# Low halves of sixteen U blocks in the sparse layer made by an accumulating DMA instead of the vector engine, with the ones-fill schedule moved to free the staging space

A Trainium2 kernel in raw Bass, reviewed for correctness before it was run.

## The reference

~~~python
import jax, jax.numpy as jnp
from jax import lax
import numpy as np
D_MODEL = 1024
BATCH = 1
SEQ = 256
DEPTH = 2
RET_HEADS = 8
RET_DK = 64
RET_DV = D_MODEL // RET_HEADS
RET_CHUNK = 128
RET_ROPE_BASE = 10000.0
ATT_HD = 64
ATT_HEADS = D_MODEL // ATT_HD
ATT_KV_HEADS = 4
WINDOW = 128
ATT_BLOCK = 128
ROPE_DIMS = ATT_HD // 4
ROPE_THETA = 500000.0
PEER_HEADS = 8
PEER_NKEYS = 128
PEER_EXPERTS = PEER_NKEYS * PEER_NKEYS
PEER_QDIM = 256
PEER_TOPK = 16
PEER_CHUNK = 128
EPS = 1e-6
NEG_INF = -1e30
kernel_name = "hybrid_retention_swa_peer_adaln"
def rmsnorm(x, g):
    xf = x.astype(jnp.float32)
    y = xf * lax.rsqrt(jnp.mean(xf * xf, axis=-1, keepdims=True) + EPS)
    return (y * g.astype(jnp.float32)).astype(x.dtype)
def rotary(t, positions, n_rot, base):
    half = n_rot // 2
    inv = jnp.power(base, -jnp.arange(half, dtype=jnp.float32) * (2.0 / n_rot))
    ang = positions.astype(jnp.float32)[..., None] * inv
    cos = jnp.cos(ang)[:, :, None, :].astype(t.dtype)
    sin = jnp.sin(ang)[:, :, None, :].astype(t.dtype)
    t1 = t[..., :half]
    t2 = t[..., half:n_rot]
    rot = jnp.concatenate([t1 * cos - t2 * sin, t2 * cos + t1 * sin], axis=-1)
    if n_rot == t.shape[-1]:
        return rot
    return jnp.concatenate([rot, t[..., n_rot:]], axis=-1)
def retention(q, k, v):
    B, S, H, dk = q.shape
    dv = v.shape[-1]
    C = RET_CHUNK
    N = S // C
    dt = q.dtype
    k = k * (dk ** -0.5)
    qc = q.reshape(B, N, C, H, dk)
    kc = k.reshape(B, N, C, H, dk)
    vc = v.reshape(B, N, C, H, dv)
    log_g = jnp.log(1.0 - jnp.power(2.0, -5.0 - jnp.arange(H, dtype=jnp.float32)))
    idx = jnp.arange(C, dtype=jnp.float32)
    diff = idx[:, None] - idx[None, :]
    decay = jnp.where(diff >= 0, jnp.exp(log_g[:, None, None] * jnp.maximum(diff, 0.0)), 0.0)
    scores = jnp.einsum('bnchd,bnmhd->bnhcm', qc, kc) * decay.astype(dt)
    inner = jnp.einsum('bnhcm,bnmhe->bnche', scores, vc)
    k_w = jnp.exp(log_g[:, None] * (C - 1.0 - idx)[None, :]).astype(dt)
    kv = jnp.einsum('bnmhd,bnmhe,hm->nbhde', kc, vc, k_w)
    chunk_decay = jnp.exp(log_g * C).astype(kv.dtype)[:, None, None]
    def step(state, kv_i):
        return state * chunk_decay + kv_i, state
    _, prev = lax.scan(step, jnp.zeros((B, H, dk, dv), kv.dtype), kv)
    q_w = jnp.exp(log_g[:, None] * (idx + 1.0)[None, :]).astype(dt)
    cross = jnp.einsum('bnchd,nbhde,hc->bnche', qc, prev, q_w)
    return (inner + cross).reshape(B, S, H, dv)
def head_groupnorm(o, g):
    B, S, H, dv = o.shape
    of = o.astype(jnp.float32)
    mu = jnp.mean(of, axis=-1, keepdims=True)
    var = jnp.mean(jnp.square(of - mu), axis=-1, keepdims=True)
    y = ((of - mu) * lax.rsqrt(var + EPS)).reshape(B, S, H * dv)
    return (y * g.astype(jnp.float32)).astype(o.dtype)
def sliding_window_attention(q, k, v, sinks):
    B, S, HQ, Dh = q.shape
    HKV = k.shape[2]
    G = HQ // HKV
    L = ATT_BLOCK
    N = S // L
    qb = (q * (Dh ** -0.5)).reshape(B, N, L, HKV, G, Dh)
    kb = k.reshape(B, N, L, HKV, Dh)
    vb = v.reshape(B, N, L, HKV, Dh)
    def with_prev(t):
        prev = jnp.concatenate([jnp.zeros_like(t[:, :1]), t[:, :-1]], axis=1)
        return jnp.concatenate([prev, t], axis=2)
    kk = with_prev(kb)
    vv = with_prev(vb)
    s = jnp.einsum('bnqhgd,bnkhd->bnhgqk', qb, kk).astype(jnp.float32)
    qi = jnp.arange(L)[:, None]
    ki = jnp.arange(2 * L)[None, :]
    rel = qi + L - ki
    kpos = jnp.arange(N)[:, None, None] * L - L + ki[None]
    valid = (rel >= 0)[None] & (rel < WINDOW)[None] & (kpos >= 0)
    s = jnp.where(valid[None, :, None, None], s, NEG_INF)
    sink = sinks.astype(jnp.float32).reshape(1, 1, HKV, G, 1, 1)
    m = jnp.maximum(jnp.max(s, axis=-1, keepdims=True), sink)
    p = jnp.exp(s - m)
    p = p / (jnp.sum(p, axis=-1, keepdims=True) + jnp.exp(sink - m))
    o = jnp.einsum('bnhgqk,bnkhd->bnqhgd', p.astype(v.dtype), vv)
    return o.reshape(B, S, HQ * Dh)
def token_mixer(h, positions, w_in, ret_gn_g, sinks, w_out):
    B, S, _ = h.shape
    widths = (RET_HEADS * RET_DK, RET_HEADS * RET_DK, RET_HEADS * RET_DV, RET_HEADS * RET_DV,
              ATT_HEADS * ATT_HD, ATT_KV_HEADS * ATT_HD, ATT_KV_HEADS * ATT_HD, D_MODEL, D_MODEL)
    cuts = [int(c) for c in np.cumsum(widths)[:-1]]
    proj = h @ w_in
    rq, rk, rv, rg, aq, ak, av, gate_a, gate_b = jnp.split(proj, cuts, axis=-1)
    rq = rotary(rq.reshape(B, S, RET_HEADS, RET_DK), positions, RET_DK, RET_ROPE_BASE)
    rk = rotary(rk.reshape(B, S, RET_HEADS, RET_DK), positions, RET_DK, RET_ROPE_BASE)
    ro = retention(rq, rk, rv.reshape(B, S, RET_HEADS, RET_DV))
    ya = head_groupnorm(ro, ret_gn_g) * jax.nn.silu(rg)
    aq = rotary(aq.reshape(B, S, ATT_HEADS, ATT_HD), positions, ROPE_DIMS, ROPE_THETA)
    ak = rotary(ak.reshape(B, S, ATT_KV_HEADS, ATT_HD), positions, ROPE_DIMS, ROPE_THETA)
    yb = sliding_window_attention(aq, ak, av.reshape(B, S, ATT_KV_HEADS, ATT_HD), sinks)
    merged = jax.nn.sigmoid(gate_a) * ya + jax.nn.sigmoid(gate_b) * yb
    return merged @ w_out
def peer(h, wq, k1, k2, u, v):
    B, S, D = h.shape
    H, K, half = PEER_HEADS, PEER_TOPK, PEER_QDIM // 2
    q = (h @ wq).reshape(B, S, H, PEER_QDIM)
    s1 = jnp.einsum('bshd,hnd->bshn', q[..., :half], k1).astype(jnp.float32)
    s2 = jnp.einsum('bshd,hnd->bshn', q[..., half:], k2).astype(jnp.float32)
    v1, i1 = lax.top_k(s1, K)
    v2, i2 = lax.top_k(s2, K)
    cand = (v1[..., :, None] + v2[..., None, :]).reshape(B, S, H, K * K)
    cand_idx = (i1[..., :, None] * PEER_NKEYS + i2[..., None, :]).reshape(B, S, H, K * K)
    top_s, pos = lax.top_k(cand, K)
    experts = jnp.take_along_axis(cand_idx, pos, axis=-1)
    gates = jax.nn.softmax(top_s, axis=-1).astype(h.dtype)
    n_chunk = (B * S) // PEER_CHUNK
    hx = h.reshape(n_chunk, PEER_CHUNK, D)
    ex = experts.reshape(n_chunk, PEER_CHUNK, H * K)
    gx = gates.reshape(n_chunk, PEER_CHUNK, H * K)
    def one_chunk(args):
        xc, ec, gc = args
        act = jax.nn.gelu(jnp.einsum('td,tkd->tk', xc, u[ec]), approximate=False)
        return jnp.einsum('tk,tkd->td', act * gc, v[ec])
    y = lax.map(one_chunk, (hx, ex, gx))
    return y.reshape(B, S, D)
def setup_inputs(seed: int = 0) -> dict:
    key = jax.random.key(seed)
    ks = jax.random.split(key, 18)
    D = D_MODEL
    in_w = 2 * RET_HEADS * RET_DK + 2 * RET_HEADS * RET_DV + ATT_HEADS * ATT_HD + 2 * ATT_KV_HEADS * ATT_HD + 2 * D
    nrm = jax.random.normal
    x = nrm(ks[0], (BATCH, SEQ, D), jnp.float32)
    c = nrm(ks[1], (BATCH, D), jnp.float32)
    positions = (jnp.arange(SEQ, dtype=jnp.int32)[None, :]
                 + jax.random.randint(ks[2], (BATCH, 1), 0, 1024, dtype=jnp.int32))
    ada_w = nrm(ks[3], (DEPTH, D, 6 * D), jnp.float32) * (0.2 * D ** -0.5)
    ada_b = nrm(ks[4], (DEPTH, 6 * D), jnp.float32) * 0.1
    norm1_g = 1.0 + 0.05 * nrm(ks[5], (DEPTH, D), jnp.float32)
    norm2_g = 1.0 + 0.05 * nrm(ks[6], (DEPTH, D), jnp.float32)
    w_in = nrm(ks[7], (DEPTH, D, in_w), jnp.float32) * D ** -0.5
    ret_gn_g = 1.0 + 0.05 * nrm(ks[8], (DEPTH, RET_HEADS * RET_DV), jnp.float32)
    sinks = 0.5 * nrm(ks[9], (DEPTH, ATT_HEADS), jnp.float32)
    w_out = nrm(ks[10], (DEPTH, D, D), jnp.float32) * D ** -0.5
    peer_wq = nrm(ks[11], (DEPTH, D, PEER_HEADS * PEER_QDIM), jnp.float32) * D ** -0.5
    peer_k1 = nrm(ks[12], (DEPTH, PEER_HEADS, PEER_NKEYS, PEER_QDIM // 2), jnp.float32) * (PEER_QDIM // 2) ** -0.5
    peer_k2 = nrm(ks[13], (DEPTH, PEER_HEADS, PEER_NKEYS, PEER_QDIM // 2), jnp.float32) * (PEER_QDIM // 2) ** -0.5
    peer_u = nrm(ks[14], (DEPTH, PEER_EXPERTS, D), jnp.float32) * D ** -0.5
    peer_v = nrm(ks[15], (DEPTH, PEER_EXPERTS, D), jnp.float32) * PEER_HEADS ** -0.5
    final_g = 1.0 + 0.05 * nrm(ks[16], (D,), jnp.float32)
    return {"x": x, "c": c, "positions": positions, "ada_w": ada_w, "ada_b": ada_b,
            "norm1_g": norm1_g, "norm2_g": norm2_g, "w_in": w_in, "ret_gn_g": ret_gn_g,
            "sinks": sinks, "w_out": w_out, "peer_wq": peer_wq, "peer_k1": peer_k1,
            "peer_k2": peer_k2, "peer_u": peer_u, "peer_v": peer_v, "final_g": final_g}
def reference(x, c, positions, ada_w, ada_b, norm1_g, norm2_g, w_in, ret_gn_g, sinks, w_out,
              peer_wq, peer_k1, peer_k2, peer_u, peer_v, final_g):
    cond = jax.nn.silu(c)
    for l in range(DEPTH):
        mod = cond @ ada_w[l] + ada_b[l]
        sh1, sc1, g1, sh2, sc2, g2 = jnp.split(mod, 6, axis=-1)
        h = rmsnorm(x, norm1_g[l]) * (1.0 + sc1[:, None]) + sh1[:, None]
        x = x + g1[:, None] * token_mixer(h, positions, w_in[l], ret_gn_g[l], sinks[l], w_out[l])
        h = rmsnorm(x, norm2_g[l]) * (1.0 + sc2[:, None]) + sh2[:, None]
        x = x + g2[:, None] * peer(h, peer_wq[l], peer_k1[l], peer_k2[l], peer_u[l], peer_v[l])
    return rmsnorm(x, final_g)
_drawn_inputs = setup_inputs
def setup_inputs(seed=0):
    import zlib
    import numpy as np
    out = dict(_drawn_inputs(seed))
    spreads = {}
    factors = {'norm1_g': 5.647, 'norm2_g': 5.557, 'ret_gn_g': 8.0, 'sinks': 32.762}
    for name, (base, spread) in spreads.items():
        noise = np.random.default_rng([zlib.crc32(name.encode()), seed]).standard_normal(out[name].shape)
        drawn = base * np.exp(spread * noise) if base else spread * noise
        out[name] = __import__('jax').numpy.asarray(drawn.astype(out[name].dtype))
    for name, factor in factors.items():
        out[name] = (out[name] * factor).astype(out[name].dtype)
    return out
~~~

## The kernel before

This version passed the check below.

Parts that the change does not touch are left out, as marked.

~~~python
from contextlib import ExitStack
import concourse.bass as bass
import concourse.mybir as mybir
import numpy as np
F32 = mybir.dt.float32
F32R = mybir.dt.float32r
F16 = mybir.dt.float16
I32 = mybir.dt.int32
U32 = mybir.dt.uint32
ALU = mybir.AluOpType
ACT = mybir.ActivationFunctionType
AX_X = mybir.AxisListType.X
ds = bass.ds
P = 128
D = 1024
SEQ = 256
DEPTH = 2
EPS = 1e-6
KC = D // P
TB = SEQ // P
RH, RDK, RDV = 8, 64, 128
AH, AKV, AHD = 16, 4, 64
ATT_SCALE = AHD ** -0.5
RSTD_FACTOR = -0.5 / D
LOW_AT = 4
PH, NKEYS, TOPK = 8, 128, 16
UNITS = TB * PH
REMOVED = -3.0e38
C_RQ, C_RK, C_RV, C_AQ, C_AK, C_AV, C_GB, C_GA, C_RG = 0, 4, 8, 16, 24, 26, 28, 36, 44
V_HALF = 512
N_WIN = 52
N_ROT = 9
GA_RAW = 41
N_WOUT, N_WQ, N_U, N_V = KC, 2 * PH, NKEYS, NKEYS
B_WIN = 0
B_WOUT = B_WIN + N_WIN
B_WQ = B_WOUT + N_WOUT
B_U = B_WQ + N_WQ
B_V = B_U + N_U
N_TOKEN = C_AQ - C_RV + C_GB - C_AV
E_WIN = N_WIN - N_TOKEN
E_WQ, E_U, E_ALL = E_WIN, E_WIN + N_WQ, E_WIN + N_WQ + N_U
N_BLOCKS = B_V + N_V
RING = 4
LONG = 16
N_MOD = 6 * KC
SH1, SC1, G1, SH2, SC2, G2 = range(0, N_MOD, KC)
MOD_FIRST = 2 * KC
MOD_GROUP = 4
MOD_V = G2
MOD_AT = (5, 7, 9, 11, 12, 13, 14, 16, 18, 19, 21, 23, 25, 27, 42, 43, 47, 49, 51, 52, 53, 54, 55, 56)
PE_GROUP = 2
MOD_WIN = MOD_V - MOD_FIRST
assert len(MOD_AT) == MOD_WIN
V_COPIES = 5
SWAPS = 4
BATCH = 8
N_GATE = SEQ // BATCH
POOL_TOK, ACT_TOK = 3, 4
GATE_SCALE = 1024.0
N_SPARSE = 32
SPARSE_LAYERS = (1,)
N_PICK = PH * TOPK
SP_GROUPS = P // N_SPARSE
SP_STEPS = N_PICK // SP_GROUPS
SP_SLOTS = 4
SPREAD_AT = 19
TOK_SPREAD_AT = 4
TOK_AT = 7
DOT_FIRST, MIX_FIRST, SP_SUM_AT = 2, 61, 120
SP_ACT_AT = 60
N_NARROW = 6
W_PJ = 0
W_DS = W_PJ + N_WIN * SEQ
DW = SEQ + P
W_PT0 = W_DS
W_HF = W_DS + RH * DW
W_SQ = W_HF + KC * SEQ
W_JUNK = W_SQ
W_ROT = W_SQ + 1024
W_DECAY = W_SQ + KC * SEQ
W_S0 = W_DECAY
W_PT1 = W_DECAY
W_TRIG = W_DECAY + RH * DW
W_MASK = W_TRIG + 4 * SEQ
W_VTOK = W_MASK + 2 * P
VW = D + AKV * AHD
W_S1 = W_VTOK + TB * VW
assert W_PT1 + AH * 2 * P == W_MASK and W_S1 + AH * 2 * P <= NKEYS * SEQ
W_QT = 0
W_KT = W_DECAY
W_SCORE = 28672
UNIT_BLOCKS = 5
Q_FIRST = 7
N_EARLY = N_WQ - Q_FIRST
N_U1 = UNIT_BLOCKS * UNITS - N_EARLY
TURN_AT = N_U1 + 2
G_FIRST = N_U1 + 5
FILL_AT = (N_U1 - 3, N_U1 - 2, N_U1 + 1, N_U1 + 2, N_U1 + 3)
M_PROD = N_U1 + 6
N_PROD = N_U - M_PROD
def wide(l, m):
    return l > 0 and (2 <= m < C_RV or C_AQ <= m < C_AV or C_GB <= m < GA_RAW)
def evicted(m):
    if m >= B_WQ:
        return E_WQ + m - B_WQ
    return m - (C_AQ - C_RV) * (m >= C_AQ) - (C_GB - C_AV) * (m >= C_GB)
def score_heads(j):
    h = 8 * (j // 4) + 4 * (j % 2) + 2 * (j // 2 % 2)
    return h, h + 1
def unit_at(i):
    pair, half, one = i // 4, i // 2 % 2, i % 2
    return PH * half + 2 * pair + one, 2 * pair + half
def sparse(l):
    return l in SPARSE_LAYERS
def dense_tokens(l):
    return SEQ - N_SPARSE if sparse(l) else SEQ
def n_gate(l):
    return dense_tokens(l) // BATCH
def gates_before(l):
    return sum(n_gate(a) for a in range(l))
def gate_after(l, b):
    return G_FIRST + b * 50 // n_gate(l)
def dot_at(j):
    return DOT_FIRST + 57 * j // (SP_STEPS - 1)
def mix_at(j):
    return MIX_FIRST + 57 * j // (SP_STEPS - 1)
K_ID, K_ONE, K_IOTA = 0, 128, 256
K_FR, K_FA, K_EPS = 384, 385, 386
K_SEL = 388
K_ALL = K_SEL + N_SPARSE
V_N1, V_N2, V_GN, V_FIN = 0, 16, 32, 48
V_ADAB = 56
V_SINK = V_ADAB + DEPTH * N_MOD
V_C = V_SINK + DEPTH * AH
V_ALL = V_C + KC
TWO_PI_1 = 6.28125
TWO_PI_2 = float(np.float32(2 * np.pi - 6.28125))
TWO_PI_3 = float(np.float32(2 * np.pi - 6.28125 - np.float64(np.float32(2 * np.pi - 6.28125))))
MAGIC = 12582912.0
PI_SAFE = 3.1415925
def ge(eng, sem, value):
    if isinstance(value, int) and value <= 0:
        return
    eng.wait_ge(sem, value)
class Steps:
# ... lines 147 to 164 left out
def build(nc, x, c, positions, consts, decay, mask, vectors, ada, win, wout, wq, keys, u, v, u_rows, out):
    ctx = ExitStack()
    with ctx:
        def sb(name, shape, dt=F32):
            return ctx.enter_context(nc.sbuf_tensor(name, shape, dt))
        def sem(name):
            return ctx.enter_context(nc.semaphore(name))
# ... lines 172 to 199 left out
        ps = ctx.enter_context(nc.psum_tensor("ps", [P, 8, 512], F32))
        trig_dram = nc.dram_tensor("trig_scratch", [P, 4 * SEQ], F32, kind="Internal").ap()
# ... lines 202 to 227 left out
        ro = words(W_PJ + C_RV * SEQ, RH, SEQ)
        mod_first = words(W_PJ, MOD_FIRST, D)
        qt = words(W_QT, 2 * PH, SEQ)
        kt = words(W_KT, 2 * PH, NKEYS)
        score = words(W_SCORE, UNITS, 2 * NKEYS)
        stage_w = hot2[:].rearrange("p s b n -> p (s b n)")
        res = hot1[:].rearrange("p s b n -> p (s b n)")[:, 0:3 * UNITS * TOPK].rearrange(
            "p (a u k) -> p a u k", a=3, u=UNITS)
        hot1h = hot1[:].rearrange("p s b n -> p (s b n)").bitcast(F16)[:, 0:2 * BATCH * NKEYS].rearrange(
            "p (s b n) -> p s b n", s=2, b=BATCH)
        hot2h = hot2[:].rearrange("p s b n -> p (s b n)").bitcast(F16).rearrange(
            "p (s b n c) -> p s b c n", s=2, b=BATCH, c=2)
        gate16 = rt[:, 2, :].bitcast(F16).rearrange("p (t c) -> p c t", c=2)
        acts = words(0, NKEYS, SEQ)
        mixed = words(0, D)
        rows_in = [t[:].rearrange("p s b n -> p (s b n)")[:, D * a:D * (a + 1)] for t in (hot1, hot2) for a in range(2)]
        u_flat = u_rows
        v_flat = v.rearrange("l m p d -> (l m p) d")
        rot_tmp = words(W_ROT, 2, 2, SEQ)
        rs = words(W_VTOK, 3, SEQ)
        tw = words(W_HF, 8, SEQ)
        sig = words(W_S1, D)
        turned_at = words(W_S1 + D, 2, SEQ)
        raw_in = [sem(f"raw_in{s}") for s in range(RING)]
        hi_ready, lo_ready, block_done, out_taken = map(sem, ("hi_ready", "lo_ready", "block_done", "out_taken"))
        small_in, vec_in, x_in, c_in, pos_in = map(sem, ("small_in", "vec_in", "x_in", "c_in", "pos_in"))
        act_step, vec_step, unit_step = map(sem, ("act_step", "vec_step", "unit_step"))
        sig_c, cond_ready, angles, trig_made, trig_out, trig_in = map(sem, (
            "sig_c", "cond_ready", "angles", "trig_made", "trig_out", "trig_in"))
        mod_in0 = [sem(f"mod_in0{s}") for s in range(MOD_FIRST)]
        scale_in = [sem(f"scale_in{g}") for g in range(MOD_FIRST // MOD_GROUP)]
# ... lines 259 to 262 left out
        keys_in = sem("keys_in")
        x_ready, sq_ready, ssq_ready, root_ready, scaled_x, hhi_ready, h_ready = map(sem, (
            "x_ready", "sq_ready", "ssq_ready", "root_ready", "scaled_x", "hhi_ready", "h_ready"))
        wide_copied = sem("wide_copied")
        swap_in = [sem(f"swap_in{s}") for s in range(2)]
        sin_done, rotated, v_copied = map(sem, ("sin_done", "rotated", "v_copied"))
        ret_scored, ret_decayed, ret_out, ret_copied = map(sem, ("ret_scored", "ret_decayed", "ret_out", "ret_copied"))
        gn_shift = sem("gn_shift")
        gn_mean, gn_sq, gn_std, gn_normed, gn_turned, gn_scaled, gates_in = map(sem, (
            "gn_mean", "gn_sq", "gn_std", "gn_normed", "gn_turned", "gn_scaled", "gates_in"))
        att_taken, mix_done = map(sem, ("att_taken", "mix_done"))
        att_scored, att_max, att_exp, att_prob, att_turned, att_copied, att_out = map(sem, (
            "att_scored", "att_max", "att_exp", "att_prob", "att_turned", "att_copied", "att_out"))
        att_masked = sem("att_masked")
        merged, mhi_ready, mlo_ready = map(sem, ("merged", "mhi_ready", "mlo_ready"))
        score_ready, score_copied = map(sem, ("score_ready", "score_copied"))
        shifted, exped, gates_ready, choice_turned, choices_ready = map(sem, (
            "shifted", "exped", "gates_ready", "choice_turned", "choices_ready"))
        hot1_ready, hot2_pool, hot2_act, hot2_dve, gate_mat, gate_used = map(sem, (
            "hot1_ready", "hot2_pool", "hot2_act", "hot2_dve", "gate_mat", "gate_used"))
        ones_ready, score_used, producted = map(sem, ("ones_ready", "score_used", "producted"))
        phi_ready, plo_ready = map(sem, ("phi_ready", "plo_ready"))
        y_done, y_copied, y_turned, y_low = map(sem, ("y_done", "y_copied", "y_turned", "y_low"))
        ident_ready, picks_ready, picks_spread = map(sem, ("ident_ready", "picks_ready", "picks_spread"))
        tok_turned, tok_copied, row_used, sp_gelu, sp_weighed = map(sem, (
            "tok_turned", "tok_copied", "row_used", "sp_gelu", "sp_weighed"))
        tok_spread = sem("tok_spread")
        row_in = [sem(f"row_in{a}") for a in range(SP_SLOTS)]
        result, stored = map(sem, ("result", "stored"))
        EV = E_ALL
        bank = lambda b: ps[:, b, :]
        E, M, Y = (0, 1), (2, 3), (4, 5, 6, 7)
        YC = (1, 0, 2, 3, 4, 5, 6, 7)
        block = ctx.enter_context(nc.Block())
        @block.sync
        def _(sp):
            def load(src, i, j, base, l):
                n = base + RING * i + j
                ge(sp, lo_ready, n - RING + 1)
                sp.dma_start(raw[:, j, :], src(l, RING * i + j)).then_inc(raw_in[j], 16)
            ada_all = ada.rearrange("l n p d -> (l n) p d")
            def mod_load(n, s, used):
                ge(sp, mod_used, used)
                sp.dma_start(mod_ring1[:, s, :], ada_all[n]).then_inc(mod_in1[s], 16)
            def swap(l, g):
                c, half = (2 * g, RDK // 2) if g < 4 else (C_AQ + 2 * (g - 4), AHD // 8)
                ge(sp, rotated, N_ROT * l + g - 1)
                sp.wait_ge(out_taken, l * EV + evicted(c + 1) + 1)
                for at in (0, half, RDK, RDK + half):
# ... lines 312 to 342 left out
            for l in range(DEPTH):
                base = l * N_BLOCKS
                for q, (count, src) in enumerate(srcs):
# ... lines 346 to 374 left out
                    if q == 4 and l + 1 < DEPTH:
                        def both(i):
                            for j in range(RING):
                                load(src, i, j, base, l)
                                if j % 2:
                                    mod_load(MOD_V + 2 * i + j // 2, j // 2, MOD_V + 2 * i + j // 2 - 1)
                        for j in range(RING):
                            load(src, 0, j, base, l)
                        sp.wait_ge(gate_used, gates_before(l + 1))
                        for s in range(2):
                            mod_load(MOD_V + s, s, 0)
                        n_both = (DEPTH * N_MOD - MOD_V) // 2
                        with sp.Fori(1, n_both) as i:
                            both(i)
                        first = n_both
                    if q == 3 and sparse(l):
                        with sp.Fori(first, TOK_SPREAD_AT) as i:
                            for j in range(RING):
                                load(src, i, j, base, l)
                        sp.wait_ge(tok_copied, 2)
                        for g in range(SP_GROUPS - 1):
                            sp.dma_start(h_tok[N_SPARSE * g:N_SPARSE * (g + 1), :], h_tok[P - N_SPARSE:P, :]).then_inc(tok_spread, 16)
                        with sp.Fori(TOK_SPREAD_AT, SPREAD_AT) as i:
                            for j in range(RING):
                                load(src, i, j, base, l)
                        sp.wait_ge(picks_ready, 1)
                        for g in range(SP_GROUPS):
                            sp.dma_start(spread[N_SPARSE * g:N_SPARSE * (g + 1)],
                                         picked[P - N_SPARSE:P, :, SP_STEPS * g:SP_STEPS * (g + 1)]).then_inc(picks_spread, 16)
                        first = SPREAD_AT
                    if first < count // RING:
                        with sp.Fori(first, count // RING) as i:
                            for j in range(RING):
                                load(src, i, j, base, l)
                    if q == 1:
                        sp.wait_ge(att_out, TB * (l + 1))
                        sp.dma_start(words(W_KT, 2 * PH * NKEYS), keys[l]).then_inc(keys_in, 16)
                    base += count
            for k in range(0, KC, 2):
                sp.wait_ge(result, k + 2)
                sp.dma_start(out[:, k:k + 2, :], hf[:, k:k + 2, :]).then_inc(stored, 16)
            sp.wait_ge(stored, 16 * (KC // 2))
        @block.gpsimd
        def _(pool):
            for l in range(DEPTH):
                pool.wait_ge(choices_ready, 2 * (l + 1))
                pool.wait_ge(gates_ready, l + 1)
                def hot(i, first=False):
                    for s in range(2):
                        b = 2 * i + s
                        if not first:
                            pool.wait_ge(gate_mat, gates_before(l) + b - 1)
                        for t in range(POOL_TOK):
                            col = ds(b * BATCH + t, 1)
                            last = nc.gpsimd.tensor_scalar(hot2[:, s, t, :], iota, rt[:, 1, col], rt[:, 2, col],
                                                           ALU.is_equal, ALU.mult)
                        last.then_inc(hot2_pool, 1)
                for i in range(n_gate(l) // 2):
                    hot(i, i == 0)
                if sparse(l):
                    pool.wait_ge(picks_spread, 16 * SP_GROUPS)
                    pool.wait_ge(gate_mat, gates_before(l + 1))
                    for j in range(2 * SP_STEPS):
                        if j >= SP_SLOTS:
                            pool.wait_ge(row_used, j - SP_SLOTS + 1)
                        k = j % SP_STEPS
                        nc.gpsimd.indirect_dma_start(
# ... lines 442 to 444 left out
        def _(act):
            st = Steps(act, act_step)
            def round_hi(n, j):
                act.wait_ge(raw_in[j], (n - j) * (16 // RING) + 16)
                ge(act, block_done, n - 1)
                nc.scalar.copy(w_hi[:, j % 2, :], raw[:, j, :]).then_inc(hi_ready, 1)
            def take(n, dst, func, j):
                act.wait_ge(block_done, n + 1)
# ... lines 453 to 470 left out
            def root(q):
                act.wait_ge(ssq_ready, q + 1)
                nc.scalar.activation(rs[:, 0, :], bank(E[1])[:, 0:SEQ], ACT.Abs_reciprocal_sqrt, bias=eps,
                                     scale=1.0 / D).then_inc(root_ready, 1)
            def norm(q, sh, n):
                l = q // 2
# ... lines 477 to 487 left out
            for l in range(DEPTH):
                norm(2 * l, SH1, l * N_BLOCKS)
                def copy_v(f):
                    act.wait_ge(block_done, l * N_BLOCKS + C_RV + 4 * (f + 1))
                    for t in range(TB):
                        nc.scalar.copy(vtok[:, t, V_HALF * f:V_HALF * (f + 1)], bank((E, M)[f][t])).then_inc(v_copied, 1)
                def copy_av():
                    act.wait_ge(block_done, l * N_BLOCKS + C_GB)
                    nc.scalar.copy(vtok[:, :, D:VW], bank(M[1]).rearrange("p (t n) -> p t n", t=TB)).then_inc(v_copied, 1)
                def copy_ret(g):
                    act.wait_ge(ret_out, 4 * l + g + 1)
# ... lines 499 to 534 left out
                def copy_p(b, g):
# ... lines 536 to 539 left out
                    else:
                        o = p_t[1][:, 2 * g:2 * g + 2, :, :]
                        i_ = bank(M[g % 2]).rearrange("p (h k n) -> p h k n", h=2, k=2)
                    nc.scalar.copy(o, i_).then_inc(att_copied, 1)
                def merged_hi(g):
                    act.wait_ge(merged, 4 * l + g + 1)
                    o = h_hi[:, 2 * g:2 * g + 2, :] if g else p_hi[:]
                    nc.scalar.copy(o, hf[:, 2 * g:2 * g + 2, :]).then_inc(mhi_ready, 1)
                for m in range(N_WIN):
                    n = l * N_BLOCKS + m
                    round_hi(n + 2, (m + 2) % RING)
                    func = ACT.Copy if m < GA_RAW else ACT.Sigmoid if m < C_RG else ACT.Silu
                    if wide(l, m):
                        act.wait_ge(block_done, n + 1)
                        nc.scalar.copy(pj[:, m:m + 1, :], bank(E[m % 2])[:, SEQ:2 * SEQ]).then_inc(wide_copied, 1)
                    elif not (C_RV <= m < C_AQ or C_AV <= m < C_GB):
                        if wide(l, m - 1):
# ... lines 557 to 571 left out
                    if m == 23:
                        nc.scalar.activation(moment[:, 3, :], moment[:, 2, :], ACT.Sqrt, bias=eps,
                                             scale=1.0 / RDV).then_inc(gn_std, 1)
                    if 25 <= m < 29:
                        normed(m - 25)
# ... lines 577 to 620 left out
                def fill(g):
                    lo, hi = M_PROD + 4 * g, min(M_PROD + 4 * g + 4, N_U)
                    nc.scalar.copy(acts[:, lo:hi, :].rearrange("p m (h t) -> p (m h) t", h=2),
                                   ones.unsqueeze(1).broadcast_to([P, 2 * (hi - lo), P])).then_inc(ones_ready, 1)
                def hot(b):
                    if b >= 2:
                        act.wait_ge(gate_mat, gates_before(l) + b - 1)
                    for t in range(ACT_TOK):
                        o = hot2[:, b % 2, POOL_TOK + t, :]
                        col = b * BATCH + POOL_TOK + t
                        nc.scalar.activation(o, iota, ACT.Square, bias=rt[:, 1, col:col + 1], scale=-1.0).then_inc(act_step, 1)
                        st.n += 1
                    st.wait()
                    for t in range(ACT_TOK):
                        o = hot2[:, b % 2, POOL_TOK + t, :]
                        col = b * BATCH + POOL_TOK + t
                        last = nc.scalar.activation(o, o, ACT.Relu, bias=rt[:, 2, col:col + 1],
                                                    scale=neg[:, b, t:t + 1])
                    last.then_inc(hot2_act, 1)
                def round_p(m, s):
                    nc.scalar.copy(p_hi[:, s, 0:nd], acts[:, ds(m, 1), 0:nd].rearrange("p a t -> p (a t)")
                                   ).then_inc(phi_ready, 1)
                nd = dense_tokens(l)
                n_fill = (N_PROD + 3) // 4
                early = (28672 // SEQ - M_PROD) // 4
                assert n_fill - early == len(FILL_AT)
                nc.scalar.activation(small[:, 0, 3, 0:1], eps, ACT.Gelu)
                for m in range(N_U):
                    n = l * N_BLOCKS + B_U + m
                    for b in range(n_gate(l)):
                        if gate_after(l, b) - 1 == m:
                            if b == 0:
                                act.wait_ge(choices_ready, 2 * (l + 1))
                            hot(b)
                    if m == N_U - 1:
                        act.wait_ge(gate_used, gates_before(l + 1))
                        for s in range(2):
                            round_p(s, s)
                    round_hi(n + 2, (n + 2) % RING)
                    act.wait_ge(block_done, n + 1)
                    if m < M_PROD:
                        o = acts[:, m:m + 1, 0:nd]
                    else:
                        if m >= M_PROD + 2:
                            act.wait_ge(producted, l * N_PROD + m - M_PROD - 1)
                        o = acted[:, m % 2:m % 2 + 1, 0:nd]
                    nc.scalar.activation(o, bank(E[m % 2])[:, 0:nd], ACT.Gelu).then_inc(out_taken, 1)
                    if m == 2:
                        copy_scores(3)
                    if sparse(l) and m in (TOK_AT + 2, TOK_AT + 3):
                        half = m - TOK_AT - 2
                        if half == 0:
                            act.wait_ge(tok_turned, 1)
                            act.wait_ge(mod_used, DEPTH * N_MOD)
                        nc.scalar.copy(h_tok[P - N_SPARSE:P, 512 * half:512 * (half + 1)], bank(M[half])[P - N_SPARSE:P]).then_inc(tok_copied, 1)
                    if 8 <= m < 8 + 4 * early and m % 4 == 0:
                        fill((m - 8) // 4)
                    if m in FILL_AT:
                        if m == FILL_AT[0]:
                            act.wait_ge(score_used, l + 1)
                        fill(early + FILL_AT.index(m))
                    if m == N_U1 - 1:
                        act.wait_ge(shifted, l + 1)
                        nc.scalar.activation(res[:, 2, :, :], res[:, 2, :, :], ACT.Exp).then_inc(exped, 1)
                def outputs(i, end=False):
                    for j in range(RING):
                        m = RING * i + j
                        n = l * N_BLOCKS + B_V + m
                        if not (end and j >= 2):
                            act.wait_ge(block_done, n + 1)
                            round_p(m + 2, j % 2)
                        if not (end and (j == 3 or j == 2 and l == DEPTH - 1)):
                            round_hi(n + 2, (j + 2) % RING)
                act.wait_ge(producted, (l + 1) * N_PROD)
                if sparse(l):
                    st.loop(SP_ACT_AT // RING, 0, outputs)
                    act.wait_ge(row_used, SP_STEPS)
# ... lines 698 to 703 left out
                for g in range(0 if sparse(l) else 4):
# ... lines 705 to 708 left out
                    nc.scalar.activation(words(W_PJ, 4, 512)[:, g, :], bank(Y[2 * (g % 2) + g // 2]), ACT.Copy,
                                         scale=1.0 / GATE_SCALE).then_inc(y_copied, 1)
            squares(2 * DEPTH)
            root(2 * DEPTH)
        @block.vector
        def _(dve):
            st = Steps(dve, vec_step)
            us = Steps(dve, unit_step)
            tt, ts, stt = nc.vector.tensor_tensor, nc.vector.tensor_scalar, nc.vector.scalar_tensor_tensor
            def low(n, j):
                dve.wait_ge(hi_ready, n + 1)
                tt(w_lo[:, j % 2, :], raw[:, j, :], w_hi[:, j % 2, :].bitcast(F32), ALU.subtract).then_inc(lo_ready, 1)
            mod_all = mod[:].rearrange("p l n -> p (l n)")
            def mod_block(s, uses):
# ... lines 723 to 762 left out
            def gains(l, gain, sc, lo, hi):
                st.link(stt(alpha[:, lo:hi], mod[:, l, sc + lo:sc + hi], 1.0, vec[:, gain + lo:gain + hi], ALU.add, ALU.mult))
                st.link(ts(alpha[:, lo:hi], alpha[:, lo:hi], RSTD_FACTOR, None, ALU.mult))
            def scale(k):
                return stt(hf[:, k, :], xT[:, k, :], alpha[:, k:k + 1], rstd, ALU.mult, ALU.mult)
            def h_low(q, sh, k):
                dve.wait_ge(hhi_ready, KC * q + k + 1)
                stt(h_lo[:, k, :], hf[:, k, :], mod[:, q // 2, sh + k:sh + k + 1], h_hi[:, k, :].bitcast(F32),
                    ALU.add, ALU.subtract).then_inc(h_ready, 1)
            def first_mods(g):
                by_pe = g >= PE_GROUP
# ... lines 774 to 791 left out
            def norm(q, gain, sc, sh, n):
# ... lines 793 to 797 left out
                for k in range(KC):
                    if q == 0 and k in (0, 4, 6):
                        for g in ((0, 1) if k == 0 else (k // 2,)):
                            first_mods(g)
                        if k == 0:
                            rstd_chain(q)
                            low(0, 0)
                    scale(k).then_inc(scaled_x, 1)
                    if k:
                        h_low(q, sh, k - 1)
# ... lines 808 to 810 left out
            for l in range(DEPTH):
# ... lines 812 to 814 left out
                def rotate(g):
# ... lines 816 to 827 left out
                    st.wait()
                    tt(x2, x2, rot_tmp[:, g % 2], ALU.add).then_inc(rotated, 1)
                def decayed(h):
                    if h == 0:
# ... lines 832 to 875 left out
                def merge(g):
# ... lines 877 to 883 left out
                    if g == 0:
                        dve.wait_ge(att_taken, 4 * (l + 1))
                    tt(h2, h2, r2, ALU.add).then_inc(merged, 1)
                def merged_lo(g):
                    h2 = slice(2 * g, 2 * g + 2)
# ... lines 889 to 897 left out
                def add_wide(m):
                    at = [j for j in range(N_WIN) if wide(l, j)].index(m)
                    dve.wait_ge(wide_copied, at + 1)
                    tt(pj[:, m, :], pj[:, m, :], bank(E[m % 2])[:, 0:SEQ], ALU.add).then_inc(out_taken, 1)
                for m in range(N_WIN):
                    n = l * N_BLOCKS + m
# ... lines 904 to 947 left out
                for k in range(KC):
# ... lines 949 to 952 left out
                    stt(xT[:, k, :], bank(4 + k // 2)[:, SEQ * (k % 2):SEQ * (k % 2 + 1)],
                        mod[:, l, G1 + k:G1 + k + 1], xT[:, k, :], ALU.mult, ALU.add).then_inc(x_ready, 1)
                low(l * N_BLOCKS + B_WQ, B_WQ % RING)
                norm(2 * l + 1, V_N2 + KC * l, SC2, SH2, l * N_BLOCKS + B_WQ)
# ... lines 957 to 1035 left out
                def weigh(b, products):
                    if b == 0:
                        dve.wait_ge(ones_ready, (l + 1) * ((N_PROD + 3) // 4))
                        dve.wait_ge(out_taken, l * EV + E_U + M_PROD)
                    else:
                        dve.wait_ge(gate_used, gates_before(l) + b)
# ... lines 1042 to 1056 left out
                def stage_picks():
# ... lines 1058 to 1061 left out
                    us.link(ts(weight, g, GATE_SCALE, None, ALU.mult))
                    ts(number.bitcast(U32), number, float(l * NKEYS * NKEYS), None, ALU.add).then_inc(picks_ready, 1)
                def dot(j):
                    if j == 0:
                        dve.wait_ge(tok_spread, 16 * (SP_GROUPS - 1))
                    dve.wait_ge(row_in[j % SP_SLOTS], 16 * (j // SP_SLOTS + 1))
                    row = rows_in[j % SP_SLOTS]
                    nc.vector.tensor_tensor_reduce(row, row, h_tok[:], 1.0, 0.0, ALU.mult, ALU.add,
                                                   dots[:, j:j + 1]).then_inc(row_used, 1)
                def weigh_dots():
                    dve.wait_ge(sp_gelu, 1)
                    tt(dots, dots, spread[:, 1, :], ALU.mult).then_inc(sp_weighed, 1)
                def mix(j):
                    n = SP_STEPS + j
                    dve.wait_ge(row_in[n % SP_SLOTS], 16 * (n // SP_SLOTS + 1))
                    row = rows_in[n % SP_SLOTS]
                    if j == 0:
                        dve.wait_ge(sp_weighed, 1)
                        ts(mixed, row, dots[:, j:j + 1], None, ALU.mult).then_inc(row_used, 1)
                    else:
                        dve.wait_ge(row_used, n)
                        stt(mixed, row, dots[:, j:j + 1], mixed, ALU.mult, ALU.add).then_inc(row_used, 1)
                weighed = products = 0
                for m in range(N_U):
                    low(n0 + m + 1, (n0 + m + 1) % RING)
                    if m < N_U1:
                        unit((m + N_EARLY) // UNIT_BLOCKS, (m + N_EARLY) % UNIT_BLOCKS)
                    if m == N_U1 - 4:
                        us.wait()
                        nc.vector.tensor_copy(sums[:, 0:1], sums[:, 0:1]).then_inc(score_used, 1)
                    if m == N_U1 - 1:
                        us.wait()
                        us.link(tt(shift_w, gt, gt[:, :, 0:1].broadcast_to([P, UNITS, TOPK]), ALU.subtract))
                        nc.vector.tensor_copy(gt, shift_w).then_inc(shifted, 1)
                    if m == N_U1:
                        dve.wait_ge(exped, l + 1)
                        us.link(nc.vector.tensor_reduce(sums, gt, AX_X, ALU.add))
                        us.link(nc.vector.reciprocal(sums, sums))
                        tt(gt, gt, sums.unsqueeze(2).broadcast_to([P, UNITS, TOPK]), ALU.mult).then_inc(gates_ready, 1)
                        if sparse(l):
                            dve.wait_ge(gates_ready, l + 1)
                            stage_picks()
# ... lines 1104 to 1126 left out
                def add_low(p):
                    dve.wait_ge(block_done, n0 + N_V - N_NARROW + p)
                    for k in (2 * p - 2, 2 * p - 1):
                        stt(xT[:, k, :], bank(YC[k])[:, nd:nd + SEQ], mod[:, l, G2 + k:G2 + k + 1], xT[:, k, :],
                            ALU.mult, ALU.add).then_inc(y_low, 1)
                def outputs(i, ada_on=False, end=False):
                    for j in range(RING):
# ... lines 1134 to 1170 left out
                for k in range(KC):
# ... lines 1172 to 1174 left out
                    else:
# ... lines 1176 to 1179 left out
                        y, to = bank(YC[k])[:, 0:nd], xT[:, k, 0:nd]
                    stt(to, y, mod[:, l, G2 + k:G2 + k + 1], to, ALU.mult, ALU.add).then_inc(x_ready, 1)
            rstd_chain(2 * DEPTH)
            for k in range(KC):
                scale(k).then_inc(result, 1)
        @block.tensor
        def _(pe):
            mm, turn = nc.tensor.matmul, nc.tensor.transpose
            def project(n, e, j, both=False, nd=SEQ):
# ... lines 1189 to 1192 left out
                for k in range(KC):
# ... lines 1194 to 1197 left out
                    else:
                        mm(o, w, h_hi[:, k, 0:nd], start=(k == 0), stop=False)
                        mm(o, w, h_lo[:, k, 0:nd], start=False, stop=False)
                pe.wait_ge(lo_ready, n + 1)
                for k in range(KC):
                    last = mm(o, w_lo[:, s, P * k:P * (k + 1)], h_hi[:, k, 0:nd], start=False, stop=(k == KC - 1),
# ... lines 1204 to 1214 left out
            def project_pair(q, n, e):
# ... lines 1216 to 1223 left out
                ge(pe, out_taken, e)
                pe.wait_ge(lo_ready, n + 1)
                for k in range(KC):
                    pe.wait_ge(hhi_ready, KC * q + k + 1)
# ... lines 1228 to 1235 left out
                with_lo(0, KC - 1).then_inc(block_done, 1)
                pe.wait_ge(lo_ready, n + 2)
                for k in range(KC):
                    low_with_hi(1, k)
# ... lines 1240 to 1260 left out
            for l in range(DEPTH):
                project_pair(2 * l, l * N_BLOCKS, l * EV)
                def project_v(m):
# ... lines 1264 to 1271 left out
                    for t in range(TB):
                        if f == 0 and q == 0:
                            pe.wait_ge(out_taken, l * EV + C_RV - 1 + t)
                        for c in range(2):
                            part(t, c, w_hi, h_hi)
                            part(t, c, w_hi, h_lo)
                    pe.wait_ge(lo_ready, n + 1)
                    for t in range(TB):
                        for c in range(2):
                            last = part(t, c, w_lo, h_hi)
                    last.then_inc(block_done, 1)
                def project_av(m):
# ... lines 1284 to 1293 left out
                    for t in range(TB):
                        for c in range(4):
                            part(t, c, w_hi, h_hi)
                            part(t, c, w_hi, h_lo)
                    pe.wait_ge(lo_ready, n + 1)
                    for t in range(TB):
                        for c in range(4):
# ... lines 1301 to 1401 left out
                for k in range(N_WOUT):
# ... lines 1403 to 1413 left out
                    if close:
                        pe.wait_ge(lo_ready, n + 1)
                        for m in range(KC):
                            part(m, 0)
# ... lines 1418 to 1421 left out
                    else:
                        for m in range(KC):
                            part(m, 0)
                            part(m, 1)
                        pe.wait_ge(lo_ready, n + 1)
                        for m in range(KC):
                            last = part(m, 2)
# ... lines 1429 to 1510 left out
                def outputs_y(i, blocks, first=False, last_ones=False):
                    for j in range(blocks):
# ... lines 1513 to 1519 left out
                        if p >= 0:
                            held = (2 * p - 2, 2 * p - 1) if p else ()
                            for which in range(3):
                                if which == 2:
                                    pe.wait_ge(lo_ready, n + 1)
                                for c in range(KC):
                                    if c not in held:
# ... lines 1527 to 1531 left out
                        else:
                            for c in (2, 3, 4, 5, 6, 7, 0, 1):
                                if begin and c == 0:
                                    pe.wait_ge(out_taken, l * EV + E_U + N_U)
                                both_y(s, c, begin)
                            pe.wait_ge(lo_ready, n + 1)
                            for c in range(KC):
                                last = part_y(s, c, 2)
                        last.then_inc(block_done, 1)
                def outputs(i, blocks, first=False):
                    for j in range(blocks):
# ... lines 1543 to 1547 left out
                        for which in range(3):
                            if which == 1:
                                pe.wait_ge(plo_ready, l * N_V + m + 1)
                            if which == 2:
                                pe.wait_ge(lo_ready, n + 1)
                            begin = first and j == 0 and which == 0
                            for t in range(TB):
# ... lines 1555 to 1577 left out
                pe.wait_ge(plo_ready, (l + 1) * N_V)
                pe.wait_ge(lo_ready, n + 1)
                q = 2 * l + 2
                if sparse(l):
# ... lines 1582 to 1607 left out
def constants():
# ... lines 1609 to 1619 left out
    con[:, K_SEL:K_SEL + N_SPARSE] = np.tile(np.eye(N_SPARSE), (SP_GROUPS, 1))
# ... lines 1621 to 1628 left out
def kernel(x, c, positions, ada_w, ada_b, norm1_g, norm2_g, w_in, ret_gn_g, sinks, w_out,
# ... lines 1630 to 1678 left out
    for name, a in ins.items():
        a = np.ascontiguousarray(a)
        arrays[f"in_{name}"] = a
        args.append(nc.dram_tensor(f"in_{name}", a.shape, mybir.dt.from_np(a.dtype), kind="ExternalInput").ap())
    out = nc.dram_tensor("out", (P, KC, SEQ), F32, kind="ExternalOutput").ap()
# ... lines 1684 to 1688 left out
~~~

## The change

The change takes the `raw - w_hi` subtraction of every fourth U block (7, 11, …, 67 of the sparse layer) off the vector engine. The scalar engine writes the negated rounded block into one of two staging buffers, and a GpSimd DMA adds the raw block from DRAM on top. The scalar engine then copies the remainder into `w_lo` and counts it on `lo_ready`. The staging buffers borrow the space of fills 5 to 7, so those fills move to blocks 66 to 68.

~~~diff
--- before.py
+++ after.py
@@ -95,9 +95,12 @@
 N_EARLY = N_WQ - Q_FIRST
 N_U1 = UNIT_BLOCKS * UNITS - N_EARLY
 TURN_AT = N_U1 + 2
 G_FIRST = N_U1 + 5
-FILL_AT = (N_U1 - 3, N_U1 - 2, N_U1 + 1, N_U1 + 2, N_U1 + 3)
+EARLY_FILLS = 5
+FILL_AT = (N_U1 - 5, N_U1 - 4, N_U1 - 3, N_U1 - 2, N_U1, N_U1 + 1, N_U1 + 2, N_U1 + 3)
+TR_FIRST, N_TR = 7, 16
+TR_BLOCKS = tuple(TR_FIRST + 4 * k for k in range(N_TR))
 M_PROD = N_U1 + 6
 N_PROD = N_U - M_PROD
 def wide(l, m):
     return l > 0 and (2 <= m < C_RV or C_AQ <= m < C_AV or C_GB <= m < GA_RAW)
@@ -120,8 +123,10 @@
 def gates_before(l):
     return sum(n_gate(a) for a in range(l))
 def gate_after(l, b):
     return G_FIRST + b * 50 // n_gate(l)
+def by_transfer(l, m):
+    return sparse(l) and m in TR_BLOCKS
 def dot_at(j):
     return DOT_FIRST + 57 * j // (SP_STEPS - 1)
 def mix_at(j):
     return MIX_FIRST + 57 * j // (SP_STEPS - 1)
@@ -239,8 +244,10 @@
             "p (s b n c) -> p s b c n", s=2, b=BATCH, c=2)
         gate16 = rt[:, 2, :].bitcast(F16).rearrange("p (t c) -> p c t", c=2)
         acts = words(0, NKEYS, SEQ)
         mixed = words(0, D)
+        tr_lo = [words((M_PROD + 4 * g) * SEQ, D) for g in (5, 7)]
+        tr_raw = words((M_PROD + 4 * 6) * SEQ, D)
         rows_in = [t[:].rearrange("p s b n -> p (s b n)")[:, D * a:D * (a + 1)] for t in (hot1, hot2) for a in range(2)]
         u_flat = u_rows
         v_flat = v.rearrange("l m p d -> (l m p) d")
         rot_tmp = words(W_ROT, 2, 2, SEQ)
@@ -282,8 +289,9 @@
             "hot1_ready", "hot2_pool", "hot2_act", "hot2_dve", "gate_mat", "gate_used"))
         ones_ready, score_used, producted = map(sem, ("ones_ready", "score_used", "producted"))
         phi_ready, plo_ready = map(sem, ("phi_ready", "plo_ready"))
         y_done, y_copied, y_turned, y_low = map(sem, ("y_done", "y_copied", "y_turned", "y_low"))
+        minus_hi, tr_loaded, tr_added = map(sem, ("minus_hi", "tr_loaded", "tr_added"))
         ident_ready, picks_ready, picks_spread = map(sem, ("ident_ready", "picks_ready", "picks_spread"))
         tok_turned, tok_copied, row_used, sp_gelu, sp_weighed = map(sem, (
             "tok_turned", "tok_copied", "row_used", "sp_gelu", "sp_weighed"))
         tok_spread = sem("tok_spread")
@@ -387,15 +395,22 @@
                         with sp.Fori(1, n_both) as i:
                             both(i)
                         first = n_both
                     if q == 3 and sparse(l):
-                        with sp.Fori(first, TOK_SPREAD_AT) as i:
+                        def beside(i):
                             for j in range(RING):
                                 load(src, i, j, base, l)
+                            ge(sp, minus_hi, i)
+                            sp.dma_start(tr_raw, u[l, RING * i + TR_FIRST]).then_inc(tr_loaded, 16)
+                        beside(0)
+                        with sp.Fori(1, TOK_SPREAD_AT) as i:
+                            beside(i)
                         sp.wait_ge(tok_copied, 2)
                         for g in range(SP_GROUPS - 1):
                             sp.dma_start(h_tok[N_SPARSE * g:N_SPARSE * (g + 1), :], h_tok[P - N_SPARSE:P, :]).then_inc(tok_spread, 16)
-                        with sp.Fori(TOK_SPREAD_AT, SPREAD_AT) as i:
+                        with sp.Fori(TOK_SPREAD_AT, N_TR) as i:
+                            beside(i)
+                        with sp.Fori(N_TR, SPREAD_AT) as i:
                             for j in range(RING):
                                 load(src, i, j, base, l)
                         sp.wait_ge(picks_ready, 1)
                         for g in range(SP_GROUPS):
@@ -416,8 +431,11 @@
             sp.wait_ge(stored, 16 * (KC // 2))
         @block.gpsimd
         def _(pool):
             for l in range(DEPTH):
+                for k in range(N_TR if sparse(l) else 0):
+                    pool.wait_ge(minus_hi, k + 1)
+                    pool.dma_start(tr_lo[k % 2], u[l, TR_BLOCKS[k]], accum_op=ALU.add).then_inc(tr_added, 16)
                 pool.wait_ge(choices_ready, 2 * (l + 1))
                 pool.wait_ge(gates_ready, l + 1)
                 def hot(i, first=False):
                     for s in range(2):
@@ -641,9 +659,9 @@
                     nc.scalar.copy(p_hi[:, s, 0:nd], acts[:, ds(m, 1), 0:nd].rearrange("p a t -> p (a t)")
                                    ).then_inc(phi_ready, 1)
                 nd = dense_tokens(l)
                 n_fill = (N_PROD + 3) // 4
-                early = (28672 // SEQ - M_PROD) // 4
+                early = EARLY_FILLS
                 assert n_fill - early == len(FILL_AT)
                 nc.scalar.activation(small[:, 0, 3, 0:1], eps, ACT.Gelu)
                 for m in range(N_U):
                     n = l * N_BLOCKS + B_U + m
@@ -664,8 +682,17 @@
                         if m >= M_PROD + 2:
                             act.wait_ge(producted, l * N_PROD + m - M_PROD - 1)
                         o = acted[:, m % 2:m % 2 + 1, 0:nd]
                     nc.scalar.activation(o, bank(E[m % 2])[:, 0:nd], ACT.Gelu).then_inc(out_taken, 1)
+                    if by_transfer(l, m + TR_FIRST):
+                        k = m // 4
+                        act.wait_ge(tr_loaded, 16 * (k + 1))
+                        nc.scalar.activation(tr_lo[k % 2].bitcast(F32R), tr_raw, ACT.Copy, scale=-1.0).then_inc(minus_hi, 1)
+                    if by_transfer(l, m + 2):
+                        k = (m + 2 - TR_FIRST) // 4
+                        act.wait_ge(lo_ready, n + 2)
+                        act.wait_ge(tr_added, 16 * (k + 1))
+                        nc.scalar.copy(w_lo[:, m % 2, :], tr_lo[k % 2]).then_inc(lo_ready, 1)
                     if m == 2:
                         copy_scores(3)
                     if sparse(l) and m in (TOK_AT + 2, TOK_AT + 3):
                         half = m - TOK_AT - 2
@@ -675,9 +702,9 @@
                         nc.scalar.copy(h_tok[P - N_SPARSE:P, 512 * half:512 * (half + 1)], bank(M[half])[P - N_SPARSE:P]).then_inc(tok_copied, 1)
                     if 8 <= m < 8 + 4 * early and m % 4 == 0:
                         fill((m - 8) // 4)
                     if m in FILL_AT:
-                        if m == FILL_AT[0]:
+                        if m == FILL_AT[3]:
                             act.wait_ge(score_used, l + 1)
                         fill(early + FILL_AT.index(m))
                     if m == N_U1 - 1:
                         act.wait_ge(shifted, l + 1)
@@ -1082,9 +1109,10 @@
                         dve.wait_ge(row_used, n)
                         stt(mixed, row, dots[:, j:j + 1], mixed, ALU.mult, ALU.add).then_inc(row_used, 1)
                 weighed = products = 0
                 for m in range(N_U):
-                    low(n0 + m + 1, (n0 + m + 1) % RING)
+                    if not by_transfer(l, m + 1):
+                        low(n0 + m + 1, (n0 + m + 1) % RING)
                     if m < N_U1:
                         unit((m + N_EARLY) // UNIT_BLOCKS, (m + N_EARLY) % UNIT_BLOCKS)
                     if m == N_U1 - 4:
                         us.wait()
~~~

## The check

The check is the build for the chip, then a run in the instruction-level simulator with its race detector on. The run must end, and the outputs must be finite and agree with the reference within bounds. The ways it can end:

A. it passes
B. a data race: two accesses to the same memory (SBUF, PSUM or DRAM) that nothing orders, a PSUM bank conflict among them
C. a semaphore race: a wait that different increments can meet, or an increment or clear that is not ordered with a wait and can change what the wait sees
D. deadlock or hang: instructions wait on each other for ever, whether the build finds the cycle, the simulator stops, or the run times out
E. NaN or inf turns up in an output or on the way
F. wrong values: finite, but they differ from the reference by more than the check allows
G. a read of memory that was never written or still holds another tile's data, or an access out of bounds
H. the build refuses the kernel: no space, an operand or instruction that the hardware rules do not allow, or a check of the builder such as low-precision accumulation
I. the chip stops the program with an error

## The review, before the run

**Constants.** `N_U1` = 71, `M_PROD` = 77, `N_PROD` = 51 and `n_fill` = 13. `EARLY_FILLS` = 5 plus eight `FILL_AT` entries gives 13, so the assert and the `ones_ready` totals hold.

**Staging space.** `tr_lo[0]`, `tr_raw` and `tr_lo[1]` take words 24832–25855, 25856–26879 and 26880–27903.
- They end below `W_SCORE` = 28672 and lie above `kt` (20480–22527).
- They overlie `vtok`, `rs` and the start of the S1 region. Those uses end before the U phase and are ordered through `block_done`, `hi_ready` and `lo_ready`.
- The last staging reads are at m = 61 (`tr_lo[0]`), 60 (`tr_raw`) and 65 (`tr_lo[1]`). Fills 5, 6 and 7 overwrite them at 66, 67 and 68 on the same engine.
- Fill 8 covers words 27904–28927 and is the first to touch `score`. It is at `FILL_AT[3]`, where the `score_used` wait now stands.

**`lo_ready` with two incrementers.**
- ACT waits `lo_ready, n + 2` before it adds count n+3.
- The next DVE `low` waits for `hi_ready` n+4, which ACT raises one trip after the copy. The increments are therefore totally ordered.
- The `w_lo` slot is `m % 2`, since `N_BLOCKS` and `B_U` are even. ACT has already waited `block_done, n + 1`, so PE has left that slot.
- Raw slots are reused only after `lo_ready`, which follows `round_hi` of the same block on ACT.

**`tr_raw`.** SP waits `minus_hi` ≥ i before load i, and ACT waits `16 * (k + 1)`. Only one load is ever in flight, so one semaphore is enough.

**Deadlock.**
- In `beside(i)`, for i ≥ 2, the load of block 4i+3 needs the low half of block 4i−1, made by ACT at m = 4i−3. `minus_hi` = i was already raised at 4i−4.
- The `tok_copied` wait comes after `beside(3)`, which supplies ACT up to m = 13. ACT raises `tok_copied` at 9 and 10.
- Pool finishes its sixteen transfers before `choices_ready` matters. No cycle found.

**Numerics and rules.** The negated F32R rounding is symmetric, and raw + (−hi) is the same difference DVE formed. The accumulate is issued from GpSimd, where the DMA page of the Trainium skill puts that feature.

**`tr_added`, the place of least trust.** Pool does `pool.wait_ge(minus_hi, k + 1)` and then issues the DMA with `.then_inc(tr_added, 16)`. It never waits for its previous DMA. ACT's schedule is:
- m = 4k: `minus_hi` becomes k+1, and DMA k may start.
- m = 4k+4: `minus_hi` becomes k+2, and DMA k+1 may start.
- m = 4k+5: `act.wait_ge(tr_added, 16 * (k + 1))`, the first wait that concerns DMA k.

At m = 4k+4 ACT has only waited for `tr_added` ≥ 16k, back at m = 4k+1. Nothing orders the end of DMA k before the start of DMA k+1. For k = 0, DMA 0 and DMA 1 can both be in flight when ACT waits for 16. With 32 increments possible, some of the 16 may come from DMA 1. The copy would then read `tr_lo[0]` before its sum has landed.

The Trainium skill's DMA page (why a DMA increments its semaphore by 16) describes exactly this and asks for one semaphore per in-flight slot. Being on one Pool queue does not order the completions.

`raw_in`, `row_in` and `swap_in` follow that rule with one semaphore per slot, and `mod_in0` has sixteen. `tok_spread` and `picks_spread` are shared but waited on only at their full total. Here two buffers share one count and the wait is partial, for k = 0 to 14.

About four blocks separate the two issues, so the values would probably come out right in a timed run. A race detector judges by ordering. It should object to the wait itself before it reports the dependent read of `tr_lo`.

Chances: A 15%, B 8%, C 68%, D 3%, E 1%, F 1%, G 1%, H 3%, I 0%.

Forecast: C

## The result

The version failed with a semaphore race.

~~~text
SemaphoreRace: Activation (I-3973) waits for semaphore $211 tr_added >= 16, which can be met by Pool (I-1201) (incremented it to 16) and also by Pool (I-1203) (incremented it to 32): on hardware the wait may pass after either.
~~~

## The repair

A later version passed the same check. Against the failing version:

~~~diff
--- before.py
+++ after.py
@@ -284,19 +284,20 @@
         merged, mhi_ready, mlo_ready = map(sem, ("merged", "mhi_ready", "mlo_ready"))
         score_ready, score_copied = map(sem, ("score_ready", "score_copied"))
         shifted, exped, gates_ready, choice_turned, choices_ready = map(sem, (
             "shifted", "exped", "gates_ready", "choice_turned", "choices_ready"))
         hot1_ready, hot2_pool, hot2_act, hot2_dve, gate_mat, gate_used = map(sem, (
             "hot1_ready", "hot2_pool", "hot2_act", "hot2_dve", "gate_mat", "gate_used"))
         ones_ready, score_used, producted = map(sem, ("ones_ready", "score_used", "producted"))
         phi_ready, plo_ready = map(sem, ("phi_ready", "plo_ready"))
         y_done, y_copied, y_turned, y_low = map(sem, ("y_done", "y_copied", "y_turned", "y_low"))
-        minus_hi, tr_loaded, tr_added = map(sem, ("minus_hi", "tr_loaded", "tr_added"))
+        minus_hi, tr_loaded = map(sem, ("minus_hi", "tr_loaded"))
+        tr_added = [sem(f"tr_added{a}") for a in range(2)]
         ident_ready, picks_ready, picks_spread = map(sem, ("ident_ready", "picks_ready", "picks_spread"))
         tok_turned, tok_copied, row_used, sp_gelu, sp_weighed = map(sem, (
             "tok_turned", "tok_copied", "row_used", "sp_gelu", "sp_weighed"))
         tok_spread = sem("tok_spread")
         row_in = [sem(f"row_in{a}") for a in range(SP_SLOTS)]
         result, stored = map(sem, ("result", "stored"))
         EV = E_ALL
         bank = lambda b: ps[:, b, :]
         E, M, Y = (0, 1), (2, 3), (4, 5, 6, 7)
@@ -428,19 +429,19 @@
             for k in range(0, KC, 2):
                 sp.wait_ge(result, k + 2)
                 sp.dma_start(out[:, k:k + 2, :], hf[:, k:k + 2, :]).then_inc(stored, 16)
             sp.wait_ge(stored, 16 * (KC // 2))
         @block.gpsimd
         def _(pool):
             for l in range(DEPTH):
                 for k in range(N_TR if sparse(l) else 0):
                     pool.wait_ge(minus_hi, k + 1)
-                    pool.dma_start(tr_lo[k % 2], u[l, TR_BLOCKS[k]], accum_op=ALU.add).then_inc(tr_added, 16)
+                    pool.dma_start(tr_lo[k % 2], u[l, TR_BLOCKS[k]], accum_op=ALU.add).then_inc(tr_added[k % 2], 16)
                 pool.wait_ge(choices_ready, 2 * (l + 1))
                 pool.wait_ge(gates_ready, l + 1)
                 def hot(i, first=False):
                     for s in range(2):
                         b = 2 * i + s
                         if not first:
                             pool.wait_ge(gate_mat, gates_before(l) + b - 1)
                         for t in range(POOL_TOK):
                             col = ds(b * BATCH + t, 1)
@@ -684,19 +685,19 @@
                         o = acted[:, m % 2:m % 2 + 1, 0:nd]
                     nc.scalar.activation(o, bank(E[m % 2])[:, 0:nd], ACT.Gelu).then_inc(out_taken, 1)
                     if by_transfer(l, m + TR_FIRST):
                         k = m // 4
                         act.wait_ge(tr_loaded, 16 * (k + 1))
                         nc.scalar.activation(tr_lo[k % 2].bitcast(F32R), tr_raw, ACT.Copy, scale=-1.0).then_inc(minus_hi, 1)
                     if by_transfer(l, m + 2):
                         k = (m + 2 - TR_FIRST) // 4
                         act.wait_ge(lo_ready, n + 2)
-                        act.wait_ge(tr_added, 16 * (k + 1))
+                        act.wait_ge(tr_added[k % 2], 16 * (k // 2 + 1))
                         nc.scalar.copy(w_lo[:, m % 2, :], tr_lo[k % 2]).then_inc(lo_ready, 1)
                     if m == 2:
                         copy_scores(3)
                     if sparse(l) and m in (TOK_AT + 2, TOK_AT + 3):
                         half = m - TOK_AT - 2
                         if half == 0:
                             act.wait_ge(tok_turned, 1)
                             act.wait_ge(mod_used, DEPTH * N_MOD)
                         nc.scalar.copy(h_tok[P - N_SPARSE:P, 512 * half:512 * (half + 1)], bank(M[half])[P - N_SPARSE:P]).then_inc(tok_copied, 1)
~~~

## Why

**The fault.** Sixteen DMAs count on one semaphore, `tr_added`, although two of them can be in flight into two different buffers. All but the last of the waits on it are for partial sums. The lines are these:

- Pool: `pool.wait_ge(minus_hi, k + 1)`, then the accumulating DMA into `tr_lo[k % 2]` with `.then_inc(tr_added, 16)`.
- ACT: `act.wait_ge(tr_added, 16 * (k + 1))`.

Only layer 1 is sparse, so Pool's loop runs once, for k = 0 to 15. In that loop Pool waits for nothing but `minus_hi` and never directly for a DMA it issued earlier.

**Order of events on ACT.** `TR_FIRST` is 7, and `TR_BLOCKS` is 7, 11, …, 67.

- m = 0: `by_transfer(l, m + TR_FIRST)` holds for block 7. ACT writes `tr_lo[0]` and raises `minus_hi` to 1, which releases DMA 0.
- m = 4: the same test holds for block 11. ACT writes `tr_lo[1]` and raises `minus_hi` to 2, which releases DMA 1.
- m = 5: `by_transfer(l, m + 2)` holds for block 7, with k = 0. ACT waits for `tr_added` ≥ 16.

DMA 1 may therefore start before anything has waited for DMA 0. When ACT reaches its wait, both may be running, and nothing orders their completions.

**The tool's message.** A wait for `tr_added >= 16` exists only for k = 0. The two Pool instructions that the message names bring the count to 16 and to 32, which are the first and second DMAs of the loop in the simulator's order. The message says that either can meet the wait.

The same pattern holds for each k from 0 to 14. DMA k+1 is released at m = 4k+4, and the first wait for DMA k is at m = 4k+5. Only k = 15 waits for the full total of 256. The message names only the first case, so the later ones come from the code alone.

**The repair.** `tr_added` becomes a list of two semaphores, one per staging buffer. The DMA increments `tr_added[k % 2]`, and ACT waits for `16 * (k // 2 + 1)` on the same one. The three edits belong together: the declaration, the increment and the wait. The line that now declares only `minus_hi` and `tr_loaded` is part of splitting the declaration.

Two DMAs with the same parity are ordered by code that was already there. DMA k+2 needs `minus_hi` = k+3, which ACT raises at m = 4k+8, after its own wait for DMA k at m = 4k+5. When DMA k+2 starts, its semaphore already holds the full count of DMA k, so each wait can be met by one DMA only.

This cures the fault and does not merely quiet the check: the count now proves that the buffer about to be copied is complete. DMA k and DMA k+1 may still overlap, as before. Making Pool wait for its previous DMA before issuing the next would also give an order, at the cost of that overlap (not run).

**What the evidence leaves open.** The fill schedule, the `tr_raw` loads and the `lo_ready` handover are the same in the repaired version, which passed, so the check has no objection to them. Whether the failing version would have given right values in the simulator, or a data race on `tr_lo` as well, is not shown.

## On a chip

It could do harm on a chip: the Trainium skill's DMA page says that a GpSimd-issued DMA gets one increment from each of sixteen engines, and that with two DMAs on one semaphore the later one's early completions can fill the earlier one's count, seen on trn2 as stale partitions. By the code, a partition read too early would still hold `-w_hi` instead of `raw - w_hi`, a gross error in `w_lo`. Whether the gap of about four blocks between the two DMAs would hide this in practice is not shown.

## The review in hindsight

The forecast was right, and the run named the pair that the review had worked out: DMA 0 and DMA 1 against the wait for 16.

The deciding step was placing three events on ACT's own trip count. `minus_hi` is raised at m = 4k and again at 4k+4, and `tr_added` is first waited on for DMA k only at 4k+5. That showed two DMAs released before the first wait, with no Pool wait for a DMA between them.

The comparison with `raw_in`, `row_in` and `swap_in`, and with the shared `tok_spread` and `picks_spread` that are waited on, in the lines printed, at their full total, separated a safe shared count from this one.

The same method cleared `tr_raw`: SP waits for `minus_hi` before each reload, so one load is in flight and `tr_loaded` may be single. The remark that values would probably come out right in a timed run was not tested by any run shown.

## What to carry to other kernels

When a change adds DMAs into alternating buffers, find the event that releases DMA k+1 and the first wait for DMA k, and place both on one engine's trip count. If the release comes first, the two DMAs need separate semaphores, or the wait must be for the running total that includes all that may be in flight, or the issuing engine must wait for DMA k before it issues DMA k+1. Issuing both from one queue, or many blocks apart, does not order their completions. With one semaphore per buffer, check as well that the next DMA into that buffer is released only after the wait on its previous one, and after the reader of the buffer has finished.
